# A change to a kernel

A Trainium2 kernel in Tile. Each change is traced through the code before it is run; then its result is given, and at the end why.

## The inputs

From the reference program:

~~~python
D_MODEL = 2048
BATCH = 1
SEQ = 256
DEPTH = 1
CTX_LEN = 256
GRID_W = 64
D_CONV = D_MODEL // 2
CONV_WIDTH = 31
CONV_PAD = (CONV_WIDTH - 1) // 2
D_HGRN = D_MODEL // 2
HGRN_HEAD_DIM = 128
HGRN_HEADS = D_HGRN // HGRN_HEAD_DIM
HGRN_CHUNK = 64
D_FF = 4 * D_MODEL
N_MOD = 6
EPS = 1e-6
D_IN = 5 * D_HGRN + 2 * D_CONV + 2 * D_MODEL
kernel_name = 'hybrid_conformer_hgrn2_diffusion_block'
_drawn_inputs = setup_inputs
def setup_inputs(seed: int = 0) -> dict:
    key = jax.random.key(seed)
    ks = jax.random.split(key, 24)
    f32 = jnp.float32
    def nrm(k, shape, scale):
        return jax.random.normal(k, shape, f32) * scale
    def gain(k, shape):
        return 1.0 + 0.05 * jax.random.normal(k, shape, f32)
    return {
        'x': nrm(ks[0], (BATCH, SEQ, D_MODEL), 1.0),
        'c': nrm(ks[1], (BATCH, D_MODEL), 1.0),
        'ctx': nrm(ks[2], (BATCH, CTX_LEN, D_MODEL), 1.0),
        'c_ctx': nrm(ks[3], (D_MODEL,), 1.0),
        'w_mod': nrm(ks[4], (DEPTH, D_MODEL, N_MOD * D_MODEL), 0.5 * D_MODEL ** -0.5),
        'b_mod': nrm(ks[5], (DEPTH, N_MOD * D_MODEL), 0.02),
        'norm_pre_mix': gain(ks[6], (DEPTH, D_MODEL)),
        'norm_post_mix': gain(ks[7], (DEPTH, D_MODEL)),
        'norm_pre_mlp': gain(ks[8], (DEPTH, D_MODEL)),
        'norm_post_mlp': gain(ks[9], (DEPTH, D_MODEL)),
        'w_in': nrm(ks[10], (DEPTH, D_MODEL, D_IN), D_MODEL ** -0.5),
        'conv_dw_w': nrm(ks[11], (DEPTH, CONV_WIDTH, D_CONV), CONV_WIDTH ** -0.5),
        'conv_dw_b': nrm(ks[12], (DEPTH, D_CONV), 0.02),
        'conv_ln_g': gain(ks[13], (DEPTH, D_CONV)),
        'conv_ln_b': nrm(ks[14], (DEPTH, D_CONV), 0.02),
        'conv_pw_w': nrm(ks[15], (DEPTH, D_CONV, D_MODEL), D_CONV ** -0.5),
        'hgrn_lb_logits': nrm(ks[16], (2, DEPTH + 1, D_HGRN), 0.5),
        'hgrn_norm_g': gain(ks[17], (DEPTH, D_HGRN)),
        'hgrn_out_w': nrm(ks[18], (DEPTH, D_HGRN, D_MODEL), D_HGRN ** -0.5),
        'w_out': nrm(ks[19], (DEPTH, D_MODEL, D_MODEL), D_MODEL ** -0.5),
        'mlp_w1': nrm(ks[20], (DEPTH, D_MODEL, D_FF), D_MODEL ** -0.5),
        'mlp_w2': nrm(ks[21], (DEPTH, D_FF, D_MODEL), D_FF ** -0.5),
    }
def setup_inputs(seed=0):
    import zlib
    import numpy as np
    out = dict(_drawn_inputs(seed))
    spreads = {}
    factors = {'ctx': 5.557,
     'c_ctx': 6.981,
     'norm_pre_mix': 3.022,
     'norm_post_mix': 3.584,
     'norm_pre_mlp': 3.554,
     'norm_post_mlp': 3.82,
     'conv_dw_b': 20.792,
     'conv_ln_g': 23.655,
     'conv_ln_b': 61.48,
     'hgrn_lb_logits': 6.371,
     'hgrn_norm_g': 5.442}
    for name, (base, spread) in spreads.items():
        noise = np.random.default_rng([zlib.crc32(name.encode()), seed]).standard_normal(out[name].shape)
        drawn = base * np.exp(spread * noise) if base else spread * noise
        out[name] = __import__('jax').numpy.asarray(drawn.astype(out[name].dtype))
    for name, factor in factors.items():
        out[name] = (out[name] * factor).astype(out[name].dtype)
    return out
~~~

## The kernel

This version passes the check below. Parts that the changes do not touch are left out, as marked.

~~~python
import collections
from contextlib import ExitStack
import numpy as np
import concourse.bass as bass
import concourse.tile as tile
from concourse import mybir
F32 = mybir.dt.float32
F32R = mybir.dt.float32r
I32 = mybir.dt.int32
U8 = mybir.dt.uint8
AF = mybir.ActivationFunctionType
ALU = mybir.AluOpType
P = 128
T = 256
D = 2048
KT = D // P
DH = 1024
NH = 8
CW = 31
PAD = 15
GW = 64
ROWS = T // GW
EPS = 1e-6
TW = 1024
PAGE = 1024
NPAGE = 29
AHEAD = 4
LAST = 3
FIRST = 3
END = 6
WARM = 28
PB = 4
LIVE = 3
RAWS = 5
KP = 12
WHOLE = 2
FETCH = 13
_PACK = [("c", 16), ("cc", 16), ("bmod", 96), ("g_pm", 16), ("g_pl", 16),
         ("dww", 8 * CW), ("dwb", 8), ("lng", 8), ("lnb", 8), ("lbl", 32), ("hng", 8), ("ident", 128)]
_OFF = {}
# ... lines 41 to 44 left out
NPACK = _o
LEVELS = (1, 2, 4, 8, 16, 32)
class Stream:
    def __init__(self, kn):
        self.kn = kn
        self.items = []
        self.done = 0
        self.behind = []
        self.ready = collections.deque()
        self.raws = collections.deque()
        self.dma = None
    def add(self, ap, paged=False):
        self.items.append((ap, None, paged))
    def add_whole(self, ap, paged=False):
        self.items.append((ap, "whole", paged))
    def add_gemv(self, ap, fn):
        self.items.append((ap, fn, False))
    def fetch(self):
        ap, fn, paged = self.items[self.done + len(self.raws)]
        kn = self.kn
        if fn == "whole" and paged:
            raw = kn.page(F32, "rawpage")[:, :TW]
        else:
            raw = kn.wp.tile([P, TW], F32, name="raw", tag="raw", bufs=RAWS)
        with ExitStack() as after:
            if kn.queued is not None and self.dma is not None:
                after.enter_context(kn.tc.issue_after(self.dma.ins))
            self.dma = kn.nc.sync.dma_start(raw, ap)
        self.raws.append(raw)
    def fetch_to(self, n):
        while len(self.raws) < n:
            out = [fn == "whole" and paged for _, fn, paged in self.items[self.done:self.done + len(self.raws) + 1]]
            if out.count(False) > RAWS or out.count(True) > FETCH - RAWS:
                return
            self.fetch()
    def whole(self):
        self.fetch_to(1)
        self.done += 1
        return self.raws.popleft()
    def prepare(self, behind=()):
# ... lines 85 to 87 left out
        raw = self.raws.popleft()
        kn = self.kn
        nc = kn.nc
        if fn is not None:
            with kn.tc.issue_after(kn.los[-1].ins):
                fn(raw)
# ... lines 94 to 96 left out
        else:
            hi = kn.wp.tile([P, TW], F32R, name="whi", tag="whi", bufs=AHEAD)
            lo = kn.wp.tile([P, TW], F32R, name="wlo", tag="wlo", bufs=AHEAD)
        with ExitStack() as after:
            for ins in self.behind[0] if self.behind else ():
                after.enter_context(kn.tc.issue_after(ins.ins))
            self.behind = self.behind[1:]
            kn.his.append(nc.scalar.activation(out=hi, in_=raw, func=AF.Copy))
            for ins in behind:
                after.enter_context(kn.tc.issue_after(ins.ins))
            kn.los.append(nc.vector.tensor_tensor(lo, raw, hi.bitcast(F32), op=ALU.subtract))
        self.ready.append((hi, lo))
    def next(self, ahead=AHEAD):
        while len(self.ready) < ahead and self.done < len(self.items):
            self.prepare()
        while ahead > 1 and self.done < len(self.items) and self.items[self.done][1] is not None:
            self.prepare()
        return self.ready.popleft()
class Kernel:
    def __init__(self, ctx, tc, a, out):
# ... lines 117 to 120 left out
        self.wp = ctx.enter_context(tc.tile_pool(name="wp", bufs=1))
        self.pg = ctx.enter_context(tc.tile_pool(name="pg", bufs=1))
        self.sp = ctx.enter_context(tc.tile_pool(name="sp", bufs=1))
        self.cp = ctx.enter_context(tc.tile_pool(name="cp", bufs=1))
        self.dr = ctx.enter_context(tc.tile_pool(name="dr", bufs=1, space=bass.MemoryType.DRAM))
        self.ps = ctx.enter_context(tc.tile_pool(name="ps", bufs=1, space=bass.MemoryType.PSUM))
# ... lines 127 to 129 left out
        self.queued = None
        self.room = True
    def push(self, gen):
        self.bg.append(gen)
        return gen
    def pump(self, us):
        self.credit = max(self.credit, min(self.credit + us, 2.5))
        for gen in list(self.bg)[:LIVE]:
            while self.credit > 0:
                try:
                    with self.tc.issue_after(self.los[-2].ins):
                        cost = next(gen)
                except StopIteration:
                    self.bg.remove(gen)
                    break
                if cost is None:
                    break
                self.credit -= cost
    def finish(self, gen):
        while gen in self.bg:
            self.credit = 100.0
            self.pump(0.0)
        self.credit = 0.0
    def pe(self, fn, *args, **kw):
        with ExitStack() as after:
            if self.queued:
                after.enter_context(self.tc.issue_after(self.queued[-1]))
            ins = fn(*args, **kw)
        if self.queued is not None:
            self.queued.append(ins.ins)
        return ins
    def page(self, dt, name):
        return self.pg.tile([P, PAGE], dt, name=name, tag="page", bufs=NPAGE)
    def bank(self):
        return self.ps.tile([P, 512], F32, name="bank", tag="bank", bufs=8)
    def small(self, n, name):
        if n <= T:
            return self.sp.tile([P, T], F32, name=name, tag="t1", bufs=7)[:, :n]
        if n <= 512:
            return self.sp.tile([P, 512], F32, name=name, tag="t2", bufs=5)[:, :n]
        return self.page(F32, name)[:, :n]
    def at(self, pages, b, n=1):
        return pages[b // PB][:, (b % PB) * T:(b % PB + n) * T]
    def pages(self, n, dt, name):
        return [self.page(dt, f"{name}{j}") for j in range(n)]
    def parts(self, n, name):
        pages = [self.page(F32R, f"{name}{j}") for j in range(n // 2)]
        return [pages[b // 2][:, (b % 2) * 512:(b % 2 + 1) * 512] for b in range(n)]
    def operand(self, parts):
        return lambda k: (parts[k][:, :T], parts[k][:, T:], parts[k])
    def split_parts(self, src, parts, b, n):
        for j in range(n):
            self.split(src[:, j * T:(j + 1) * T], parts[b + j][:, :T], parts[b + j][:, T:])
    def total(self, acc, out):
        t = self.small(T, "terms")
        self.nc.scalar.copy(out=t, in_=acc[:, T:])
        self.nc.vector.tensor_tensor(out, acc[:, :T], t, op=ALU.add)
    def totals(self, accs, out):
        for j, acc in enumerate(accs):
            self.total(acc, out[:, j * T:(j + 1) * T])
        return out
    def split(self, src, hi, lo):
        return self.nc.scalar.activation(out=hi, in_=src, func=AF.Copy), self.nc.vector.tensor_tensor(lo, src, hi.bitcast(F32), op=ALU.subtract)
    def mm3(self, out, w, x, first, last):
        mm = self.nc.tensor.matmul
        self.pe(mm, out, w[0], x[0], start=first, stop=False)
        self.pe(mm, out, w[0], x[1], start=False, stop=False)
        self.pe(mm, out, w[1], x[0], start=False, stop=last)
    def mm2(self, bank, w, x, ks, nk):
        nc = self.nc
        cut = lambda i: slice(i * P, (i + 1) * P)
        for i, k in enumerate(ks):
            nc.tensor.matmul(bank, w[0][:, cut(i)], x(k)[2], start=(k == 0), stop=False)
        for i, k in enumerate(ks):
            nc.tensor.matmul(bank[:, T:], w[1][:, cut(i)], x(k)[0], start=False, stop=(k == nk - 1))
    def mm3r(self, out, x, w, first, last):
        mm = self.nc.tensor.matmul
        self.pe(mm, out, x[0], w[0], start=first, stop=False)
        self.pe(mm, out, x[0], w[1], start=False, stop=False)
        self.pe(mm, out, x[1], w[0], start=False, stop=last)
    def blocks(self, n, x, nk, evac, us, group=2, first=0):
        for b0 in range(first, first + n, group):
            accs = []
            for j in range(group):
                accs.append(self.bank())
                for h in range(nk // 8):
                    hi, lo = self.stream.next()
                    self.mm2(accs[j], (hi, lo), x, range(8 * h, 8 * h + 8), nk)
                    if h < nk // 8 - 1 or j < group - 1:
                        self.pump(us)
            evac(b0, accs)
            self.pump(us)
    def tokens(self, x, evac, us, end=False, nk=KT, groups=2, pairs=False, pre=None, halves=False, begin=None, turnwise=False, keep=False):
        order = [(tb, j) for j in range(2) for tb in range(2)] if pairs else [(tb, j) for tb in range(2) for j in range(2)]
        def banks(g):
            accs = [self.bank() for _ in range(4)]
            def part(w, k, tb, j):
                xh, xl = x(k)[:2]
                t, c = slice(tb * P, (tb + 1) * P), slice(j * 512, (j + 1) * 512)
                self.mm3r(accs[2 * tb + j], (xh[:, t], xl[:, t]), (w[0][:, c], w[1][:, c]), k == 0, k == (nk - END if end and g == groups - 1 and halves and (tb, j) == order[-1] else nk) - 1)
            return accs, part
        ahead = nk // 2 if turnwise else 0
        begun = []
        for g in range(groups if ahead else 0):
            self.room = not keep
            begun.append(banks(g))
            for k in range(ahead):
                if pre is not None:
                    pre(g, k)
                w = self.stream.next(AHEAD)
# ... lines 240 to 242 left out
        for g in range(groups):
            last = end and g == groups - 1
            n = nk - (END if last else LAST)
            self.room = not keep
            accs, part = begun[g] if ahead else banks(g)
            for k in range(ahead, n):
                self.room = not keep or not ahead and 4 <= k < 7
                if pre is not None:
                    pre(g, k)
                w = self.stream.next(AHEAD)
# ... lines 253 to 255 left out
            ws = [self.stream.next(min(AHEAD, nk - k) if last else AHEAD) for k in range(n, nk)]
            if last and begin is not None:
                next(begin)
                for tb, j in order[:3]:
# ... lines 260 to 274 left out
            for tb, j in order:
                if last and halves and (tb, j) == order[-1]:
                    accs[-1] = [accs[-1]]
                    for h in range(2):
                        accs[-1].append(self.bank()[:, :T])
                        c = slice(j * 512 + h * T, j * 512 + (h + 1) * T)
                        for k, w in enumerate(ws):
                            xh, xl = x(n + k)[:2]
                            t = slice(tb * P, (tb + 1) * P)
                            self.mm3r(accs[-1][-1], (xh[:, t], xl[:, t]), (w[0][:, c], w[1][:, c]), k == 0, k == len(ws) - 1)
                    continue
                for k, w in enumerate(ws):
                    part(w, n + k, tb, j)
# ... lines 288 to 290 left out
    def cut(self, pages, tb, c):
        return pages[2 * tb + c // 2][:, (c % 2) * 512:(c % 2 + 1) * 512]
    def squares(self, out, src):
        junk = self.small(src.shape[-1], "junk")
        self.nc.scalar.activation(out=junk, in_=src, func=AF.Square, accum_out=out)
    def squares2(self, out, src):
        junk = self.small(512, "junk")
        h = src.shape[-1] // 2
        self.nc.scalar.activation(out=junk[:, :h], in_=src[:, :h], func=AF.Square, accum_out=out[:, 0:1])
        s = src[:, h:]
        self.nc.vector.scalar_tensor_tensor(junk[:, h:], s, 1.0, s, op0=ALU.mult, op1=ALU.mult, accum_out=out[:, 1:2])
    def rstd_tok(self, parts):
        r = self.cp.tile([P, 1], F32, name="rtok", tag="rtok", bufs=4)
        self.summed = self.nc.vector.tensor_reduce(r, parts, axis=mybir.AxisListType.X, op=ALU.add)
        return r, *self.rstd(r, r, 1.0 / D)
    def rstd(self, ms, out, scale):
        nc = self.nc
        sqrt = nc.scalar.activation(out=out, in_=ms, func=AF.Sqrt, scale=scale, bias=self.eps)
        return sqrt, nc.vector.reciprocal(out=out, in_=out)
    def run(self):
        nc, a = self.nc, self.a
        pack = self.cp.tile([P, NPACK], F32, name="pack")
# ... lines 313 to 315 left out
        self.ones = self.cp.tile([P, P], F32, name="ones")
        nc.vector.memset(self.ones, 1.0)
        self.ones_r = self.cp.tile([P, P], F32R, name="ones_r")
        nc.scalar.copy(out=self.ones_r, in_=self.ones)
        self.grow, self.grow_gen = {}, {}
        self.mean = self.cp.tile([P, P], F32, name="mean")
        nc.vector.memset(self.mean, 1.0 / DH)
        self.eps = self.cp.tile([P, 1], F32, name="eps")
        nc.vector.memset(self.eps, EPS)
        self.vp = []
        self.modv = self.cp.tile([P, 2 * KT], F32, name="modv")
        self.dot = self.cp.tile([P, 64], F32, name="dot")
# ... lines 328 to 331 left out
        sc = self.cp.tile([P, 32], F32, name="silu_c")
# ... lines 333 to 337 left out
        self.lb = self.cp.tile([P, 16], F32, name="lb")
        self.lbm = self.cp.tile([P, 16], F32, name="lbm")
        mx = self.cp.tile([P, 16], F32, name="lb_mx")
        e2 = self.cp.tile([P, 32], F32, name="lb_e")
# ... lines 342 to 352 left out
        for k in range(KT):
            if k < WHOLE:
                for t in range(KT // 4):
                    st.add_whole(a["wms"][KT // 4 * k + t], paged=True)
            else:
                st.add_whole(a["wmd"][k - WHOLE])
                if k % 4 == 0:
                    st.add(a["wf0"][k // 4])
                for t in range(KP // 4):
                    st.add_whole(a["wm0"][KP // 4 * (k - WHOLE) + t], paged=True)
            if k % 2 == 0:
                st.add(a["wi0"][k // 2])
# ... lines 365 to 369 left out
        for j in range(2):
            for b in range(32):
                gq.append((a["wmt"][j * 32 + b], lambda raw, j=j, b=b: self.dots(raw, j, b)))
        for i in range(2):
            for h in range(2):
                for k in range(KT):
                    gq.append((a["wm1"][(i * KT + k) * 2 + h], lambda raw, i=i, k=k, h=h: self.gemv(raw, i, k, h)))
        def gemv(n):
            for _ in range(n):
                if gq:
                    st.add_gemv(*gq.popleft())
        def w_in(b):
            for h in range(2):
                st.add(a["wi1"][2 * b + h])
# ... lines 384 to 408 left out
        def w1(q):
            for b in range(32):
                st.add(a["w1"][q * 32 + b], paged=q == 0 and 0 < b < FIRST)
                if b % 6 == 5:
                    gemv(1)
        def w2(q):
            for b in range(32):
                st.add(a["w2"][q * 32 + (b // 8 % 2 * 2 + b // 16) * 8 + b % 8], paged=q == 3 and 32 - END <= b < 32 - LAST)
                if b % 6 == 5:
                    gemv(1)
        for q in range(4):
            w1(q)
            w2(q)
        assert not gq
        bc = lambda r, n: r.rearrange("p (o t) -> p o t", o=1).broadcast_to([P, n, T])
        xt = [self.pages(4, F32, "x") for i in range(2)]
        xT = self.pages(8, F32, "xT")
        hp, hparts = [], [[], []]
        r4 = self.cp.tile([P, 4], F32, name="r4")
        first = self.cp.tile([P, 1], F32, name="first")
        ssq0 = self.cp.tile([P, 8], F32, name="ssq0")
# ... lines 430 to 435 left out
        for i in range(2):
            ps = self.bank()
            for n, k in enumerate(range(KP, KT)):
                self.pe(nc.tensor.transpose, out=ps[:, n * P:(n + 1) * P], in_=sc[:, i * KT + k:i * KT + k + 1].broadcast_to([P, P]), identity=v["ident"])
            nc.scalar.copy(out=srow[:, i * 512:(i + 1) * 512], in_=ps)
        st.fetch_to(FETCH)
        def block(k):
            return xT[k // 2][:, k % 2 * 512:(k % 2 + 1) * 512]
        def turn_inputs():
            junk = [self.page(F32, "junk")[:, :TW] for i in range(2)]
            square = [None, None]
            for h in range(2):
                for i in range(2):
# ... lines 449 to 454 left out
                    for k in range(8 * h, 8 * h + 8, 2):
# ... lines 456 to 465 left out
                        else:
                            with self.tc.issue_after(square[1].ins):
                                self.last = nc.scalar.copy(out=o, in_=pv)
            nc.vector.tensor_reduce(r4, ssq0.rearrange("p (t n) -> p t n", n=2), axis=mybir.AxisListType.X, op=ALU.add)
            self.rstd(r4, r4, 1.0 / D)
# ... lines 471 to 477 left out
        def normed(k, *behind):
            x = block(k)
            with ExitStack() as after:
                for ins in behind:
                    after.enter_context(self.tc.issue_after(ins.ins))
                self.last3 = nc.vector.tensor_tensor(x, x, rrow, op=ALU.mult)
        def hx(i):
            return self.operand(hparts[i])
        A = self.cp.tile([P, 2 * KT], F32, name="A")
        Av = A.rearrange("p (i k) -> p i k", i=2)
        B = self.cp.tile([P, 2 * KT], F32, name="B")
# ... lines 489 to 491 left out
        def both(k):
            pg = hp[k].rearrange("p (i s t) -> p s i t", i=2, s=2)
            return pg[:, 0], pg[:, 1]
        fq = collections.deque()
        bias1 = self.cp.tile([P, KT], F32, name="bias1")
# ... lines 497 to 510 left out
        def gates(accs):
            e = self.page(F32, "fg")
            for d, acc in enumerate(accs):
                o = e[:, 2 * d * T:2 * (d + 1) * T]
                if d:
                    o = bass.AP(o.tensor, o.offset + T, [o.ap[0], [-T, 2], [1, T]])
                    acc = acc.rearrange("p (i t) -> p i t", i=2)
                nc.scalar.activation(out=o, in_=acc, func=AF.Sigmoid)
            return e
# ... lines 520 to 559 left out
        def sums(k, *behind):
            if k < WHOLE:
                return None
            part = self.cp.tile([P, 4], F32, name="part", tag="part", bufs=2)
# ... lines 564 to 575 left out
        def parts(q, *behind, lo=()):
            st.behind = [behind]
            st.prepare(lo)
            q.append(st.ready.popleft())
# ... lines 580 to 630 left out
        masks = self.cp.tile([P, 6 * 64], U8, name="masks")
# ... lines 632 to 641 left out
        def ev_q(b, accs):
            acc = self.totals(accs, self.small(512, "sum"))
            sg = self.small(512, "sg")
            nc.scalar.activation(out=sg, in_=acc, func=AF.Sigmoid)
            nc.vector.scalar_tensor_tensor(self.at(self.qp, b, 2), acc, P ** -0.5, sg, op0=ALU.mult, op1=ALU.mult)
        self.blocks(8, hlat, KT, ev_q, 1.2)
        self.on = []
        self.osq = self.cp.tile([P, 2 * NH], F32, name="osq")
        self.ended = 0
# ... lines 651 to 669 left out
        def ev_cg(b, accs):
            acc = self.totals(accs, self.at(cgp, b, 2))
            nc.scalar.activation(out=acc, in_=acc, func=AF.Sigmoid)
# ... lines 673 to 675 left out
        RW = GW + 2 * PAD
# ... lines 677 to 681 left out
        def ev_cv(b, accs):
            acc = self.totals(accs, self.small(512, "sum"))
            sg = self.at(cgp, b, 2)
            if b < 4:
                for j in range(2):
                    nc.vector.tensor_tensor(uhv[b + j][:, :, PAD:PAD + GW], acc[:, j * T:(j + 1) * T].rearrange("p (r w) -> p r w", r=ROWS),
                                            sg[:, j * T:(j + 1) * T].rearrange("p (r w) -> p r w", r=ROWS), op=ALU.mult)
            else:
                nc.vector.tensor_tensor(uvv[:, b - 4:b - 2, :], acc.rearrange("p (b t) -> p b t", b=2), sg.rearrange("p (b t) -> p b t", b=2), op=ALU.mult)
# ... lines 691 to 694 left out
        def ev_g(tb, c, acc):
            s = self.sg[tb][:, c * 512:(c + 1) * 512]
            nc.scalar.activation(out=s, in_=acc, func=AF.Sigmoid)
            nc.vector.tensor_tensor(s, acc, s, op=ALU.mult)
# ... lines 699 to 702 left out
        def ev_gate(i):
            def ev(tb, c, acc):
                if c % 2 == 0:
                    gp[i][2 * tb + c // 2] = self.page(F32, "gate")
                nc.scalar.activation(out=self.cut(gp[i], tb, c), in_=acc, func=AF.Sigmoid)
            return ev
# ... lines 709 to 712 left out
        def ev_ho(tb, c, acc):
            y = self.cut(gp[1], tb, c)
            nc.vector.tensor_tensor(y, acc, y, op=ALU.mult)
# ... lines 716 to 718 left out
        def ev_pw(tb, c, acc):
            z, y = self.cut(gp[0], tb, c), self.cut(gp[1], tb, c)
            nc.vector.tensor_tensor(z, acc, z, op=ALU.mult)
            nc.vector.tensor_tensor(z, z, y, op=ALU.add)
        def turn_z():
            for k in range(0, KT, 2):
                ps = self.bank()
                for j in range(2):
                    o = (k + j) % 8 * P
                    for tb in range(2):
                        nc.tensor.transpose(out=ps[:, j * T + tb * P:j * T + (tb + 1) * P], in_=gp[0][2 * tb + k // 8][:, o:o + P], identity=v["ident"])
                self.split(ps, self.at(zh, k, 2), self.at(zl, k, 2))
                yield
        zturn = turn_z()
        def pre_pw(g, k):
            for _ in range(2 * (g == 1 and k > 2)):
                next(zturn)
        def pre_wo(g, k):
            if g == 0 and 2 < k < 7:
                next(zturn)
            if g == 0 and 7 < k < 12:
                j = k - 8
                with self.tc.issue_after(self.los[-1].ins):
                    nc.gpsimd.dma_start(xr[j][:, :TW], a["x"][(j // 2) * P:(j // 2 + 1) * P, (j % 2) * TW:(j % 2 + 1) * TW])
# ... lines 743 to 746 left out
        ssq = self.cp.tile([P, 9], F32, name="ssq")
        def gain_row(i, c):
            self.finish(self.grow_gen[i, c // 2])
            return self.grow[i, c // 2][:, (c % 2) * 512:(c % 2 + 1) * 512]
        ssq2 = self.cp.tile([P, 4], F32, name="ssq2")
        sx, sxy, syy = (self.cp.tile([P, n], F32, name=f"s{n}{m}") for m, n in enumerate((4, 4, 5)))
        A2 = self.cp.tile([P, KT], F32, name="A2")
        def gained(tb, c, acc):
            nc.vector.tensor_tensor(self.cut(yp, tb, c), acc, gain_row(0, c), op=ALU.mult)
        less, more = (self.cp.tile([P, 1], F32, name=f"sxx{n}") for n in range(2))
        def square(out, src):
            nc.vector.scalar_tensor_tensor(self.small(src.shape[-1], "junk"), src, 1.0, src, op0=ALU.mult, op1=ALU.mult, accum_out=out)
# ... lines 759 to 795 left out
        def dot(x, y, c):
            return nc.vector.scalar_tensor_tensor(self.small(512, "junk"), y, 2.0, x, op0=ALU.mult, op1=ALU.mult, accum_out=sxy[:, c:c + 1])
        def scale(tb, i, r, s=slice(0, 512)):
            return nc.vector.tensor_scalar(out=self.cut(yp, tb, i)[:, s], in0=self.cut(xr, tb, i)[:, s], scalar1=r, scalar2=None, op0=ALU.mult)
        def total(parts):
            out = self.cp.tile([P, 1], F32, name="total", tag="total", bufs=4)
            return out, nc.vector.tensor_reduce(out, parts, axis=mybir.AxisListType.X, op=ALU.add)
        def ev_last(x, y, q, acc):
# ... lines 804 to 814 left out
            t, u = (self.cp.tile([P, 1], F32, name=f"u{n}") for n in range(2))
# ... lines 816 to 818 left out
            r2 = self.cp.tile([P, 1], F32, name="r2")
# ... lines 820 to 824 left out
            self.diags = d2, d12
            def add(i, s, scaled=True):
                x1 = self.cut(xr, 1, i)[:, s]
                nc.vector.scalar_tensor_tensor(x1, self.cut(yp, 1, i)[:, s], r, x1, op0=ALU.mult, op1=ALU.add)
                return scaled and scale(1, i, r2, s)
# ... lines 830 to 842 left out
            def ev(tb, c, acc):
                if c % 2 == 0:
                    self.hidden[tb] = self.page(F32, "turned")
                r = self.small(512, "relu")
                nc.scalar.activation(out=r, in_=acc, func=AF.Relu)
                sq = self.small(512, "rsq")
                nc.scalar.activation(out=sq, in_=r, func=AF.Square)
                self.turn_blocks(self.hidden[tb], c % 2, sq)
                if (tb, c % 2) == (1, 1):
                    turns.setdefault(q, []).append(self.push(self.turn_hidden(hid, q, list(self.hidden))))
# ... lines 853 to 855 left out
        def gained2(yp, tb, c, s=slice(0, 512)):
            nc.vector.tensor_tensor(self.cut(yp, tb, c)[:, s], self.cut(y2, tb, c)[:, s], gain_row(1, c)[:, s], op=ALU.mult)
        def down(q):
            uh_, ul_ = hid[q]
            def pre(g, k):
                if (g, k) == (1, 6):
                    self.finish(turns[q][1])
            def ev(tb, c, acc):
# ... lines 864 to 869 left out
                if q < 3:
                    return
                if not end:
                    self.squares(ssq[:, 4 * tb + c:4 * tb + c + 1], y)
                    gained2(yp, tb, c)
# ... lines 875 to 889 left out
                for i in range(4):
                    x1, o = self.cut(xr, tb, i), self.out[tb * P:(tb + 1) * P, i * 512:(i + 1) * 512]
                    if end and i == 0:
                        halves = [(self.bank()[:, :T], slice(h * T, (h + 1) * T)) for h in range(2)]
                        for ps, s in halves:
                            nc.tensor.matmul(ps, v["ident"], x1[:, s], start=True, stop=False)
                        self.warm(10)
                        diag = self.small(P, "diag")
                        nc.scalar.activation(out=diag, in_=v["ident"], func=AF.Copy, scale=r)
                        for ps, s in halves:
                            nc.tensor.matmul(ps, diag, self.cut(yp, tb, i)[:, s], start=False, stop=True)
                        for ps, s in halves:
                            nc.scalar.copy(out=x1[:, s], in_=ps)
                            nc.scalar.dma_start(o[:, s], x1[:, s])
                        continue
                    for s in (slice(0, T), slice(T, 512)) if end and i in (1, 3) else (slice(0, 512),):
                        nc.vector.scalar_tensor_tensor(x1[:, s], self.cut(yp, tb, i)[:, s], r, x1[:, s], op0=ALU.mult, op1=ALU.add)
                        nc.sync.dma_start(o[:, s], x1[:, s])
            yp = self.pages(4, F32, "gained") if q == 3 else None
            self.tokens(lambda k: (self.at(uh_, k), self.at(ul_, k)), ev, 1.4, end=q == 3, halves=q == 3, pre=pre, turnwise=True, keep=True)
        for q in range(4):
            up(q)
            down(q)
    def first_up(self, y, x, A, B, h2):
# ... lines 914 to 918 left out
        def load(k, *behind, lo=()):
            st.behind = [behind] if behind else []
            st.prepare(lo)
            ws[k] = st.ready.popleft()
        def put(o, k, tb):
            return self.pe(nc.tensor.transpose, out=o, in_=y[2 * tb + k // 8][:, k % 8 * P:(k % 8 + 1) * P], identity=ident)
        def high(k, tb, ps):
            a, b = cols(k)
            return nc.scalar.activation(out=h2[k][:, toks[tb]], in_=ps, func=AF.Identity, scale=a, bias=b)
        def low(k, tb, t):
            return nc.vector.tensor_tensor(h2[k][:, T:][:, toks[tb]], t, h2[k][:, toks[tb]].bitcast(F32), op=ALU.subtract)
        def full(ps, k):
            a, b = cols(k)
            t = self.small(ps.shape[-1], "turned")
            return t, nc.scalar.activation(out=t, in_=ps, func=AF.Identity, scale=a, bias=b)
        def mm(k, tb, j, term):
            x_, w_ = ((0, 0), (0, 1), (1, 0))[term]
            self.pe(nc.tensor.matmul, accs[tb][j], h2[k][:, x_ * T:(x_ + 1) * T][:, toks[tb]], ws[k][w_][:, j * 512:(j + 1) * 512],
                    start=(k == 0 and term == 0), stop=(k == KT - 1 and term == 2))
        def row(k, tb, terms=(0, 1, 2)):
            for j in range(2):
                for term in terms:
                    mm(k, tb, j, term)
# ... lines 942 to 1007 left out
        for k in range(FIRST, KT):
# ... lines 1009 to 1018 left out
            if k == FIRST:
                load(k + 1, last, lo=[done])
            elif k < KT - 1:
                ws[k + 1] = st.next(min(AHEAD, 1 + (k - FIRST) // 2))
            for tb in range(2):
# ... lines 1024 to 1040 left out
    def split_at(self, src, parts, t):
        return self.split(src, parts[:, t], parts[:, T:][:, t])
    def turn_blocks(self, page, j, src):
        out = page[:, :TW].rearrange("p (j b r) -> p b j r", j=4, b=8)[:, 4 * j:4 * j + 4]
        self.nc.vector.transpose(out=out, in_=src.rearrange("p (b j r) -> p b j r", b=4, j=4))
    def turn_hidden(self, hid, q, pages):
# ... lines 1047 to 1049 left out
        for tb in range(2):
            back.append(self.swapped(pages[tb]))
        for _ in range(10):
            yield None
# ... lines 1054 to 1063 left out
    def warm(self, n=WARM):
        ps = self.bank()
        for _ in range(n):
            self.pe(self.nc.tensor.matmul, ps[:, :P], self.ones_r, self.ones_r, start=True, stop=True)
    def swapped(self, page):
        nc = self.nc
        there = self.dr.tile([P, TW], F32, name="there", tag="there", bufs=4)
        nc.gpsimd.dma_start(there, page[:, :TW])
        back = self.page(F32, "back")[:, :TW]
        for j in range(4):
            nc.gpsimd.dma_start(back[32 * j:32 * j + 32].rearrange("c (i f) -> c i f", i=4),
                                there[:, j * T:(j + 1) * T].rearrange("(i c) f -> c i f", i=4))
        return back
# ... lines 1077 to 1090 left out
    def dots(self, raw, j, b):
        nc = self.nc
        if b == 0:
            self.srow = self.silu_row()
        if (j, b) == (0, 20):
            self.load_row(1)
        nc.vector.scalar_tensor_tensor(raw, raw, 1.0, self.srow, op0=ALU.mult, op1=ALU.mult, accum_out=self.dot[:, 32 * j + b:32 * j + b + 1])
        if (j, b) == (1, 31):
            o = 3 * KT
            nc.vector.tensor_tensor(self.dot[:, 0:32], self.dot[:, 0:32], self.dot[:, 32:64], op=ALU.add)
            nc.vector.tensor_tensor(self.modv, self.dot[:, 0:32], self.v["bmod"][:, o:o + 32], op=ALU.add)
    def load_row(self, j):
        self.crow = self.page(F32, "silu_row")[:, :TW]
        with self.tc.issue_after(self.stream.dma.ins):
            self.nc.sync.dma_start(self.crow, self.a["crow"][j:j + 1, :].partition_broadcast(P))
    def silu_row(self):
        nc = self.nc
        row = self.crow
        for i in range(2):
            s = row[:, i * 512:(i + 1) * 512]
            t = self.small(512, "sig")
            nc.scalar.activation(out=t, in_=s, func=AF.Sigmoid)
            nc.vector.tensor_tensor(s, s, t, op=ALU.mult)
        return row
    def gain_row(self, acc, i, h):
# ... lines 1116 to 1119 left out
        yield None
        while not self.room:
            yield None
        nc.vector.tensor_tensor(acc[0:1, :], acc[0:1, :], b, op=ALU.add)
        parts = []
        for j in range(2):
            parts.append([self.sp.tile([P, 512], F32R, name="gpart", tag="t2", bufs=5) for i in range(2)])
# ... lines 1127 to 1139 left out
    def values(self, ch, hx, tiles, begun=None):
        nc = self.nc
        accs = [self.bank() for _ in range(4)]
        for kq in range(begun is not None, 8):
            hi, lo = tiles()
            for k2 in range(2):
                k = 2 * kq + k2
                s = slice(k2 * 512, (k2 + 1) * 512)
                cuts = [(accs[2 * i + tb], slice(tb * P, (tb + 1) * P), *hx(i)(k)[:2]) for i in range(2) for tb in range(2)]
                first, last = k == 2 * (begun is not None), k == KT - 1
                def small_terms(o, t, xl):
                    self.pe(nc.tensor.matmul, o, xl[:, t], hi[:, s], start=False, stop=last)
# ... lines 1152 to 1160 left out
            if kq == 7:
                self.vp.append(begun or self.pages(2, F32, f"v{ch}"))
                for i in range(2):
                    for tb in range(2):
# ... lines 1165 to 1167 left out
                        else:
                            nc.scalar.copy(out=v, in_=acc)
            yield
    def values_begun(self, hx, w):
        nc = self.nc
        pages = self.pages(2, F32, "v1")
        for i in range(2):
            accs = [self.bank() for _ in range(2)]
            for k in range(2):
                s = slice(k * 512, (k + 1) * 512)
                xh, xl = hx(i)(k)[:2]
                for tb in range(2):
                    t, o = slice(tb * P, (tb + 1) * P), accs[tb]
                    self.pe(nc.tensor.matmul, o, xh[:, t], w[0][:, s], start=(k == 0), stop=False)
                    self.pe(nc.tensor.matmul, o, xh[:, t], w[1][:, s], start=False, stop=False)
                    self.pe(nc.tensor.matmul, o, xl[:, t], w[0][:, s], start=False, stop=(k == 1))
            for tb in range(2):
                self.last4 = nc.scalar.copy(out=pages[i][:, tb * 512:(tb + 1) * 512], in_=accs[tb])
        return pages
    def head(self, h, e, vp):
        nc = self.nc
        ev = e[:, :TW].rearrange("p (i t) -> p i t", t=T)
        for d in range(2):
            s = e[:, 2 * d * T:2 * (d + 1) * T]
            nc.vector.tensor_scalar(out=s, in0=s, scalar1=self.lbm[:, 8 * d + h:8 * d + h + 1], scalar2=self.lb[:, 8 * d + h:8 * d + h + 1],
                                    op0=ALU.mult, op1=ALU.add)
        yield 0.7
        x6 = self.sp.tile([P, 6 * T], F32, name="x6", tag="x6", bufs=2)
        nc.scalar.activation(out=x6[:, 0:2 * T], in_=e[:, 0:2 * T], func=AF.Copy, scale=-1.0, bias=1.0)
        nc.scalar.activation(out=x6[:, 4 * T:6 * T], in_=e[:, 2 * T:4 * T], func=AF.Copy, scale=-1.0, bias=1.0)
        q = self.at(self.qp, h)
        nc.vector.tensor_tensor(x6[:, 2 * T:4 * T].rearrange("p (i t) -> p i t", t=T), ev[:, 2:0:-1, :],
                                q.rearrange("p (o t) -> p o t", o=1).broadcast_to([P, 2, T]), op=ALU.mult)
        ks = self.small(T, "ksum")
        nc.vector.tensor_tensor(ks, x6[:, T:2 * T], x6[:, 4 * T:5 * T], op=ALU.add)
        yield 1.0
        sc = self.small(512, "sc")
        sc4 = sc.rearrange("p (c t) -> p c t", c=4)
        near = sc[:, P:2 * P]
        near2 = near.rearrange("p (b t) -> p b t", b=2)
        def halves(o, step, n, m):
            return bass.AP(x6.tensor, x6.offset + o, [x6.ap[0], [2 * m, n // (2 * m)], [step + m, 2], [1, m]])
        def side(name, o, step, m):
            t = self.small(T, name)
            nc.scalar.copy(out=t.rearrange("p (n s m) -> p n s m", s=2, m=m), in_=halves(o, step, T, m))
            return t
        def decay(m):
            lo = x6[:, 0:3 * T].rearrange("p (n w) -> p n w", w=2 * m)[:, :, 0:m]
            hi = x6[:, 3 * T:6 * T].rearrange("p (n w) -> p n w", w=2 * m)[:, :, m:2 * m]
            d = e[:, 0:4 * T].rearrange("p (n w) -> p n w", w=2 * m)
            nb = 3 * T // (2 * m)
            no = T // (2 * m)
            nc.vector.tensor_tensor(lo, lo, d[:, 0:nb, m:m + 1].broadcast_to([P, nb, m]), op=ALU.mult)
            nc.vector.tensor_tensor(hi, hi, d[:, no:no + nb, 0:1].broadcast_to([P, nb, m]), op=ALU.mult)
            if m < 128:
                nc.vector.tensor_tensor(d[:, :, 0:1], d[:, :, 0:1], d[:, :, m:m + 1], op=ALU.mult)
        for levels in ((0, 1, 2), (4, 8, 16), (32, 64, 128)):
            ops = []
            for m in levels:
                if m == 0:
                    ops.append((m, ks, q))
                    continue
                if m == 128:
                    yield None
                    break
                left = side("left", T, 3 * T, m)
                right = None
                if m != levels[-1]:
                    right = side("right", 2 * T, T, m)
                ops.append((m, left, right))
                yield None
                if right is not None:
                    decay(m)
                    yield 1.2
            ps = self.bank()
            for n, (m, left, right) in enumerate(ops):
                for b in range(2):
                    for g in range(2):
                        o = b * P + g * 64
                        r = b * P + (1 - g) * 64 if m == 64 else o
                        nc.tensor.matmul(ps[64 * g:64 * g + 64, n * P + b * 64:n * P + b * 64 + 64], left[:, o:o + 64],
                                         right[:, r:r + 64] if right is not None else halves(2 * T + o, T, 64, m), start=True, stop=True)
            if levels[-1] == 128:
                far = self.bank()
                for b in range(2):
                    w = x6[:, T:T + P] if b == 0 else x6[:, 4 * T + P:5 * T]
                    r = x6[:, 3 * T + P:4 * T] if b == 0 else x6[:, 2 * T:2 * T + P]
                    nc.tensor.matmul(far[:, b * P:(b + 1) * P], w, r, start=True, stop=True)
            for n, (m, _, _) in enumerate(ops):
                pv = ps[:, n * P:(n + 1) * P].rearrange("p (b t) -> p b t", b=2)
                if m == 0:
                    nc.scalar.copy(out=near, in_=ps[:, n * P:(n + 1) * P])
                elif m == 64:
                    for g in range(2):
                        nc.scalar.copy(out=sc4[64 * g:64 * g + 64, 0::3, 64 - 64 * g:128 - 64 * g], in_=pv[64 * g:64 * g + 64])
                else:
                    i = LEVELS.index(m)
                    nc.vector.copy_predicated(near2, self.masks[:, i:i + 1, :].broadcast_to([P, 2, 64]), pv)
            if levels[-1] == 128:
                for g in range(2):
                    nc.scalar.copy(out=sc4[64 * g:64 * g + 64, 0::3, 64 * g:64 * g + 64], in_=near2[64 * g:64 * g + 64])
                nc.scalar.copy(out=sc4[:, 1:3, :], in_=far[:, :T].rearrange("p (b t) -> p b t", b=2))
            decay(levels[-1])
            yield 1.8
        yield None
        pt = self.bank()
        for j, o in enumerate((0, P, 5 * T, 5 * T + P)):
            nc.tensor.transpose(out=pt[:, j * P:(j + 1) * P], in_=x6[:, o:o + P], identity=self.v["ident"])
        kt = self.small(512, "kt")
        nc.scalar.copy(out=kt, in_=pt)
        yield None
        c = (h % 4) * P
        ps = self.bank()
        for d in range(2):
            for tb in range(2):
                nc.tensor.matmul(ps[:, d * P:(d + 1) * P], kt[:, (2 * d + tb) * P:(2 * d + tb + 1) * P],
                                 vp[1][:, tb * 512 + c:tb * 512 + c + P], start=(tb == 0), stop=(tb == 1))
        st = self.small(T, "state")
        nc.scalar.copy(out=st, in_=ps[:, 0:T])
        yield None
        po = self.bank()
        for tb in range(2):
            o = po[:, tb * P:(tb + 1) * P]
            for d in range(2):
                nc.tensor.matmul(o, x6[:, (3 - d) * T + tb * P:(3 - d) * T + (tb + 1) * P], st[:, d * P:(d + 1) * P], start=(d == 0), stop=False)
            for sb in range(2):
                nc.tensor.matmul(o, sc[:, sb * T + tb * P:sb * T + (tb + 1) * P], vp[0][:, sb * 512 + c:sb * 512 + c + P], start=False, stop=(sb == 1))
        if h % PB == 0:
            self.on.append(self.page(F32, "o"))
        o = self.at(self.on, h)
        nc.scalar.copy(out=o, in_=po[:, :T])
        for tb in range(2):
            junk = self.small(P, "junk")
            nc.scalar.activation(out=junk, in_=o[:, tb * P:(tb + 1) * P], func=AF.Square, accum_out=self.osq[:, 2 * h + tb:2 * h + tb + 1])
        self.ended += 1
    def readout(self, j):
        nc = self.nc
        while self.ended < 4 * (j + 1):
            yield None
        r = self.osq[:, 8 * j:8 * j + 8]
# ... lines 1308 to 1323 left out
    def conv(self, uhv, uvv):
# ... lines 1325 to 1348 left out
        def sums(src):
            red = self.small(512, "lnred")
            for j in range(2):
                nc.vector.tensor_reduce(red[:, j * T:(j + 1) * T], kt_(src[j]).rearrange("p b t -> p t b"), axis=mybir.AxisListType.X, op=ALU.add)
            return red
        def mean(red):
            m = self.bank()
            for j in range(2):
                nc.tensor.matmul(m[:, :T], self.mean, red[:, j * T:(j + 1) * T], start=(j == 0), stop=(j == 1))
            return m
# ... lines 1359 to 1364 left out
        mu = self.small(T, "lnmu")
        nc.scalar.copy(out=mu, in_=m[:, :T])
        for j in range(2):
            nc.vector.tensor_tensor(kt_(y[j]), kt_(y[j]), bc(mu), op=ALU.subtract)
# ... lines 1369 to 1393 left out
_IN = [("pack", (P, NPACK), F32), ("x", (T, D), F32), ("ctx", (T, D), F32), ("bgain", (4, TW), F32), ("gain", (4, TW), F32), ("masks", (P, 6 * 64), I32),
       ("wms", (WHOLE * KT // 4, P, TW), F32), ("wm0", ((KT - WHOLE) * KP // 4, P, TW), F32), ("wmd", (KT - WHOLE, P, TW), F32), ("crow", (2, TW), F32), ("wmt", (64, P, TW), F32), ("wm1", (64, P, TW), F32), ("wi0", (16, P, TW), F32), ("wf0", (4, P, TW), F32), ("wi1", (80, P, TW), F32),
       ("wi2", (80, P, TW), F32),        ("wpw", (16, P, TW), F32), ("who", (16, P, TW), F32), ("wo", (32, P, TW), F32), ("w1", (128, P, TW), F32), ("w2", (128, P, TW), F32)]
def _masks():
    s, t = np.arange(P)[:, None] % 64, np.arange(64)[None, :]
    out = []
    for m in LEVELS:
        out.append((s // (2 * m) == t // (2 * m)) & (s // m != t // m))
    return np.concatenate([o.astype(np.int32) for o in out], axis=1)
def kernel(x, c, ctx, c_ctx, w_mod, b_mod, norm_pre_mix, norm_post_mix, norm_pre_mlp, norm_post_mlp,
# ... lines 1404 to 1409 left out
    def cb(w):
        w = f(w)
        kt, n = w.shape[0] // P, w.shape[1] // P
        return w.reshape(kt // 8, 8, P, n, P).transpose(3, 0, 2, 1, 4).reshape(-1, P, TW)
    def rows(w):
        n = w.shape[0] // P
        return w.reshape(n, P, 2, TW).transpose(2, 0, 1, 3).reshape(-1, P, TW)
    def row(w):
        w = f(w)
        return w.reshape(8, 2, P, w.shape[1] // 512, 512).transpose(3, 0, 2, 1, 4).reshape(-1, P, TW)
    def by_block(w):
        n = w.shape[0] // P
        return w.reshape(n // 4, 4, P, 2, KT, P)[:, :, :, ::-1].transpose(4, 0, 2, 1, 3, 5).reshape(-1, P, TW)
# ... lines 1423 to 1455 left out
    a = {n: nc.dram_tensor(n, s, dt, kind="ExternalInput").ap() for n, s, dt in _IN}
    out = nc.dram_tensor("out", (T, D), F32, kind="ExternalOutput").ap()
# ... lines 1458 to 1463 left out
~~~

## The check

Each version is built for the chip and then run in the instruction-level simulator with its race detector on. The run must end, and the outputs must be finite and agree with the reference within bounds. A version can fail by a data race, a semaphore race, a deadlock, NaN or inf, wrong values, a read of memory that it has not written, or a refusal by the build. The simulator fills memory that was never written with NaN and refuses most reads of bytes that still belong to an earlier tile. Tile gives a tile its slot at its first write; tiles of one tag take their slots in the order in which the code first writes them, while other ready work may be reordered; a deadlock over slots is found when the kernel is built.

## Change 1, to the kernel above

~~~diff
--- before.py
+++ after.py
@@ -164,7 +164,7 @@
         return self.ps.tile([P, 512], F32, name="bank", tag="bank", bufs=8)
     def small(self, n, name):
         if n <= T:
-            return self.sp.tile([P, T], F32, name=name, tag="t1", bufs=7)[:, :n]
+            return self.sp.tile([P, T], F32, name=name, tag="t1", bufs=11)[:, :n]
         if n <= 512:
             return self.sp.tile([P, 512], F32, name=name, tag="t2", bufs=5)[:, :n]
         return self.page(F32, name)[:, :n]
@@ -1192,6 +1192,8 @@
             nc.vector.tensor_scalar(out=s, in0=s, scalar1=self.lbm[:, 8 * d + h:8 * d + h + 1], scalar2=self.lb[:, 8 * d + h:8 * d + h + 1],
                                     op0=ALU.mult, op1=ALU.add)
         yield 0.7
+        while self.ended < h - 1:
+            yield None
         x6 = self.sp.tile([P, 6 * T], F32, name="x6", tag="x6", bufs=2)
         nc.scalar.activation(out=x6[:, 0:2 * T], in_=e[:, 0:2 * T], func=AF.Copy, scale=-1.0, bias=1.0)
         nc.scalar.activation(out=x6[:, 4 * T:6 * T], in_=e[:, 2 * T:4 * T], func=AF.Copy, scale=-1.0, bias=1.0)
@@ -1221,38 +1223,32 @@
             nc.vector.tensor_tensor(hi, hi, d[:, no:no + nb, 0:1].broadcast_to([P, nb, m]), op=ALU.mult)
             if m < 128:
                 nc.vector.tensor_tensor(d[:, :, 0:1], d[:, :, 0:1], d[:, :, m:m + 1], op=ALU.mult)
-        for levels in ((0, 1, 2), (4, 8, 16), (32, 64, 128)):
+        for levels in ((0, 1, 2, 4), (8, 16, 32, 64)):
             ops = []
             for m in levels:
                 if m == 0:
                     ops.append((m, ks, q))
-                    continue
-                if m == 128:
+                elif m == 64:
+                    ops.append((m, None, None))
+                else:
+                    left = side("left", T, 3 * T, m)
+                    right = side("right", 2 * T, T, m) if m != levels[-1] else None
+                    ops.append((m, left, right))
                     yield None
-                    break
-                left = side("left", T, 3 * T, m)
-                right = None
-                if m != levels[-1]:
-                    right = side("right", 2 * T, T, m)
-                ops.append((m, left, right))
-                yield None
-                if right is not None:
-                    decay(m)
-                    yield 1.2
+                    if right is not None:
+                        decay(m)
+                        yield 1.2
+            yield None
             ps = self.bank()
             for n, (m, left, right) in enumerate(ops):
                 for b in range(2):
                     for g in range(2):
                         o = b * P + g * 64
-                        r = b * P + (1 - g) * 64 if m == 64 else o
-                        nc.tensor.matmul(ps[64 * g:64 * g + 64, n * P + b * 64:n * P + b * 64 + 64], left[:, o:o + 64],
-                                         right[:, r:r + 64] if right is not None else halves(2 * T + o, T, 64, m), start=True, stop=True)
-            if levels[-1] == 128:
-                far = self.bank()
-                for b in range(2):
-                    w = x6[:, T:T + P] if b == 0 else x6[:, 4 * T + P:5 * T]
-                    r = x6[:, 3 * T + P:4 * T] if b == 0 else x6[:, 2 * T:2 * T + P]
-                    nc.tensor.matmul(far[:, b * P:(b + 1) * P], w, r, start=True, stop=True)
+                        if m == 64:
+                            w, r = x6[:, T + o + 3 * T * g:][:, :64], x6[:, 2 * T + b * P + (1 - g) * (T + 64):][:, :64]
+                        else:
+                            w, r = left[:, o:o + 64], right[:, o:o + 64] if right is not None else halves(2 * T + o, T, 64, m)
+                        nc.tensor.matmul(ps[64 * g:64 * g + 64, n * P + b * 64:n * P + b * 64 + 64], w, r, start=True, stop=True)
             for n, (m, _, _) in enumerate(ops):
                 pv = ps[:, n * P:(n + 1) * P].rearrange("p (b t) -> p b t", b=2)
                 if m == 0:
@@ -1260,15 +1256,21 @@
                 elif m == 64:
                     for g in range(2):
                         nc.scalar.copy(out=sc4[64 * g:64 * g + 64, 0::3, 64 - 64 * g:128 - 64 * g], in_=pv[64 * g:64 * g + 64])
+                        nc.scalar.copy(out=sc4[64 * g:64 * g + 64, 0::3, 64 * g:64 * g + 64], in_=near2[64 * g:64 * g + 64])
                 else:
                     i = LEVELS.index(m)
                     nc.vector.copy_predicated(near2, self.masks[:, i:i + 1, :].broadcast_to([P, 2, 64]), pv)
-            if levels[-1] == 128:
-                for g in range(2):
-                    nc.scalar.copy(out=sc4[64 * g:64 * g + 64, 0::3, 64 * g:64 * g + 64], in_=near2[64 * g:64 * g + 64])
-                nc.scalar.copy(out=sc4[:, 1:3, :], in_=far[:, :T].rearrange("p (b t) -> p b t", b=2))
             decay(levels[-1])
-            yield 1.8
+            yield 1.9
+        yield None
+        far = self.bank()
+        for b in range(2):
+            w = x6[:, T:T + P] if b == 0 else x6[:, 4 * T + P:5 * T]
+            r = x6[:, 3 * T + P:4 * T] if b == 0 else x6[:, 2 * T:2 * T + P]
+            nc.tensor.matmul(far[:, b * P:(b + 1) * P], w, r, start=True, stop=True)
+        nc.scalar.copy(out=sc4[:, 1:3, :], in_=far[:, :T].rearrange("p (b t) -> p b t", b=2))
+        decay(128)
+        yield 1.2
         yield None
         pt = self.bank()
         for j, o in enumerate((0, P, 5 * T, 5 * T + P)):
~~~

### Trace

1. The hunks, in order:
   - `small`: tag "t1" goes from 7 to 11 slots of 1 KiB per partition.
   - `head`, before `x6`: a loop `while self.ended < h - 1: yield None`.
   - Levels regrouped from (0,1,2),(4,8,16),(32,64,128) to (0,1,2,4),(8,16,32,64). Level 64 no longer makes copies, and an extra `yield None` precedes `ps`.
   - Level 64 matmuls read `x6` directly. The `far` matmuls leave the loop.
   - The copy from `near2` to the diagonal of `sc4` moves into the `m == 64` branch.
   - `far`, its copy and `decay(128)` stand after the loop, with new yields.

2. Space, in bytes per partition.
   - Pages: 29*4096 = 118784. raw/whi/wlo: 13*4096 = 53248.
   - sp: 11*1024 + 5*2048 + 2*6144 = 33792. Sum: 205824.
   - The page on SBUF in the Trainium skill gives about 208 KiB usable, so about 7,000 remain for `cp`.
   - Printed `cp`: pack 600*4 = 2400; ones, ones_r, mean 1536; modv 128, dot 256, silu_c 128; the lb group 320; A, B, bias1 320; masks 384; osq 64; A2 64; the many small ones, padded to 32 bytes each, roughly 800. That is near 6400.
   - About 600 bytes stay for the tiles of left-out lines. `srow`, `rrow` and the diagonals are allocated in lines left out, so this cannot be summed fully. The printed lines fit; a residual risk stays.

3. Level 64, left operand.
   - The old copy was `side("left", T, 3 * T, 64)`: `halves(T, 3T, T, 64)` has steps [128, 2], [3T+64, 2], [1, 64]. The slice at o = 128b + 64g is therefore x6 column T + 128b + g(3T+64) = T + o + 3Tg.
   - New: `x6[:, T + o + 3 * T * g:][:, :64]`. Equal. The largest start is 256+192+768 = 1216, ending at 1280 < 1536.

4. Level 64, right operand.
   - Old: slice r = 128b + (1-g)64 of `side("right", 2T, T, 64)`, i.e. 2T + 128b + (1-g)(T+64).
   - New: `2 * T + b * P + (1 - g) * (T + 64)`. Equal, with the last column at 512+128+320+64 = 1024.
   - Operands are fp32 in SBUF on 128 partitions with 64 columns. Output starts at partition 0 or 64, which are column-tile positions the TensorE page allows.

5. Does level 64 see the right decay state?
   - Previously the copies came after `decay(32)` and before `decay(64)`.
   - Now m=32 has `right` because `m != levels[-1]` (64), so `decay(32)` runs inside the loop. The matmuls follow, then `decay(levels[-1])` = `decay(64)`.
   - In the first group, m=4 has right None. It reads `halves(2T+o, T, 64, 4)` after `decay(2)`, and `decay(4)` comes after the matmuls. m=8 then starts from the state after 4.
   - The chain 1,2,4,8,16,32,64,128 is intact. The new direct reads of `x6` are followed by a VectorE write in `decay(64)`; Tile tracks that WAR.

6. `far`.
   - Old: read after `decay(64)`, before `decay(128)`. New: the loop's last act is `decay(64)`, then `far`, then `decay(128)`. Same state.
   - `decay(128)`: nb = 768//256 = 3, no = 1, so d[:, 1:4] of four blocks. In bounds.

7. `ps` width. Four levels use n*128 up to 384+128 = 512 columns of fp32, exactly one bank. Every product is one matmul with `start=True, stop=True`. Clearing bits on a bank does not clear data, per the PSUM page, so finished neighbours stay. `pv` for n=3 is inside.

8. Order inside `sc`.
   - `near` is `sc` columns 128..255, i.e. `sc4[:, 1]`.
   - It is filled by m=0, then predicated by 1,2,4 and by 8,16,32. In the second group m=64 is last in `ops`, so `near2` is complete when the new copy reads it.
   - That copy writes blocks 0 and 3, while `near2` lies in block 1, so nothing overlaps. For g=0 the off-diagonal copy writes columns 64..127 and the diagonal copy 0..63; g=1 swaps them. All of blocks 0 and 3 is written.
   - Blocks 1 and 2 are overwritten by the `far` copy later, a write after a read of `near2`, tracked by Tile. `LEVELS.index` is called only for 1..32.

9. Slots of "t1".
   - First group of a head: ks, l1, r1, l2, r2, l4 = 6. Second: l8, r8, l16, r16, l32, r32 = 6.
   - Can two heads reach 12 against 11 slots and lock? A head whose six tiles are all placed can run its matmuls and free them, as nothing in them needs a later t1 tile.
   - A cycle needs both heads unfinished: at most 5 + 5 = 10. One slot still cycles, and tiles such as "terms" and "state" need only that slot, being read by work that needs no further t1 tile.
   - A third generator holding one t1 tile over yields (such as `lnmu` in `conv`) at that exact moment would close the room. Much of `conv` is left out. `list(self.bg)[:LIVE]` places it within reach only once at most two heads stand before it, and the moment must coincide. Unproven, small.

10. Is a third head excluded?
    - Head h goes past the gate when ended >= h-1, so heads 0..h-2 are done and only h-1 and h hold `x6`. That matches `x6` with 2 slots.
    - Head 0 tests 0 < -1, head 1 tests 0 < 0: both pass. Head 2 waits for ended = 1, head 7 for 6.

11. Can the gate spin for ever? It yields None, so `pump` goes to the next generator, and heads of smaller h stand earlier if pushed in order (the push lines are left out). `finish` repeats `pump` with credit 100, and each round advances the first heads. `readout` waits on the same count and does not block the heads before it.
    `self.ended = 0` precedes the printed code after `ev_q`, and a head needs the filled `self.qp` anyway.

12. Does pacing hold pages longer?
    - The cost per head was 0.7+1.0+1.2+1.8+2.4+1.8+2.4+1.8 = 13.1. It is now 1.7+2.4+1.9+3.6+1.9+1.2 = 12.7.
    - Free yields grow by only one besides the gate's. Page "fg" and page "o" keep nearly the same lifetimes. The gate removes only a third head that `x6` would have held back.

13. Banks: `ps` and `far` were both open in the old last group. Now each is allocated and consumed within one step, so the peak falls. "t2" holds one `sc` per active head, as before, and `kt` frees itself.

14. Weighing: indices, decay state, bank width and write coverage all agree with the old arithmetic. Riskiest are the direct `x6` reads at level 64, closed by `decay(32)` running before and `decay(64)` after them. The remaining doubts are the 4 KiB of growth against left-out `cp` tiles and a slot cycle on "t1" with a third generator. Neither is shown by a printed line, so the forecast is that the version passes.

Verdict before the run: it passes the check (chance of passing: 77 in 100).

### Result

The version passed the check.

## Why change 1 passed

A near version deadlocked:

~~~text
DeadlockException: Deadlock detected!
Tile x6_3375 (needed by I-3376, InstActivation from kernel.py::1196) is waiting for a slot of tag 'x6' (without tag= or offset=, a tile's tag is its name) of pool 'sp' (bufs=2); all of that tag's slots are held by x6_2895, x6_3188.
Tile whi_3621 (needed by I-3623, InstActivation from kernel.py::104) is waiting for a slot of tag 'whi' (without tag= or offset=, a tile's tag is its name) of pool 'wp' (bufs=4); all of that tag's slots are held by whi_3333, whi_3389, whi_3480, whi_3531.
[cut]
~~~

From that version to this one:

~~~diff
--- before.py
+++ after.py
@@ -1193,4 +1193,6 @@
                                     op0=ALU.mult, op1=ALU.add)
         yield 0.7
+        while self.ended < h - 1:
+            yield None
         x6 = self.sp.tile([P, 6 * T], F32, name="x6", tag="x6", bufs=2)
         nc.scalar.activation(out=x6[:, 0:2 * T], in_=e[:, 0:2 * T], func=AF.Copy, scale=-1.0, bias=1.0)
~~~

The place that could most easily break is the "x6" tag: `bufs=2`, while `pump` serves `list(self.bg)[:LIVE]` with `LIVE = 3`. The near version lacks only `while self.ended < h - 1: yield None`. Its message has x6_3375 waiting for a slot held by x6_2895 and x6_3188, so a third head had begun while two still held theirs. It also has whi_3621 waiting on four held "whi" slots. The rest is cut; likely an older head's remaining reads of `x6`, written later and tied by `issue_after(self.los[-2].ins)` to a later weight split, could not come before the waiting tiles.

The gate counts finished heads. `self.ended += 1` follows the last `x6` matmuls in program order, and head h writes `x6` only when at least h-1 earlier heads have reached it. At most one earlier head is unfinished, so two slots suffice when the third is written. The section on the check says that tiles of one tag are first written in the order of the code; with the message it follows that a release must not depend on work behind the waiting tile.

The values hold because `decay(32)` precedes and `decay(64)` follows the direct reads. The kernel before the change has no gate; likely its pacing protected it, with 11 `yield None` per head against 12 now besides the gate.

On a chip. No chip run of this version is shown, and a pass in the simulator leaves that open.

The trace in hindsight. The forecast was right. Step 10 decided it: the gate leaves two holders of `x6` for two slots. Step 12 is false: "The gate removes only a third head that `x6` would have held back". Without the gate the build deadlocks, so the third head is not merely held back. Its cost sums, 13.1 and 12.7, recount correctly, as do 205824 bytes in step 2 and six "t1" tiles per group in step 9. The weighing put the risk on the level 64 reads and missed the slot cycle on "x6". The pass settles the space doubt of step 2 and the "t1" doubt of step 9 for this build. Steps 2, 9 and 11 leaned on left-out lines.

To carry over. When a change adds yields to generators that share a slotted tag, compare how many can be live with the tag's `bufs`, and check that, where all `bufs` slots are held, some holder's last read is written before the next generator's first write.
